# A change to a kernel

A Trainium2 kernel in raw Bass. Each change is traced through the code before it is run; then its result is given, and at the end why.

## The inputs

From the reference program:

~~~python
D_MODEL = 1024
BATCH = 1
SEQ = 256
DEPTH = 2
HEAD_DIM = 64
RET_HEADS = 4
RET_DK = 64
RET_DV = 128
DIL_HEADS = 4
SB_HEADS = 4
MIX_WIDTH = RET_HEADS * RET_DV + DIL_HEADS * HEAD_DIM + SB_HEADS * HEAD_DIM
IN_SIZES = (RET_HEADS * RET_DK, RET_HEADS * RET_DK, RET_HEADS * RET_DV, RET_HEADS * RET_DV,
            DIL_HEADS * HEAD_DIM, DIL_HEADS * HEAD_DIM, DIL_HEADS * HEAD_DIM,
            SB_HEADS * HEAD_DIM, SB_HEADS * HEAD_DIM, SB_HEADS * HEAD_DIM)
IN_WIDTH = sum(IN_SIZES)
D_FF = 2816
BLOCK = 128
RET_CHUNK = 128
WINDOWS = (128, 512, 2048)
DILATIONS = (1, 4, 16)
ROPE_THETA = 10000.0
ALPHA = (2.0 * DEPTH) ** 0.25
BETA = (8.0 * DEPTH) ** -0.25
LN_EPS = 1e-5
GN_EPS = 1e-6
FFN_RES = 0.5
N_MOD = 9
GRID_W = 64
CTX_LEN = 256
N_Q_HEADS = 8
N_KV_HEADS = 2
ATTN_WIDTH = N_Q_HEADS * HEAD_DIM
KV_WIDTH = N_KV_HEADS * HEAD_DIM
Q_BLOCK = 128
POOL_WINDOWS = (2, 4, 8, 16)
N_POOL_GROUPS = 4
POOL_GROUP_DIM = 128
CONV_WIDTH = D_MODEL
CONV_K = 3
def setup_inputs(seed=0):
    out = dict(first_inputs(seed))
    for name, value in second_inputs(seed + 1).items():
        if name != "x":
            out[name + "_2"] = value
    return out
def setup_inputs(seed=0):
    import zlib
    import numpy as np
    out = dict(_drawn_inputs(seed))
    spreads = {}
    factors = {'b_ada': 5.326,
     'ctx_2': 8.0,
     'c_ctx_2': 5.193,
     'b_mod_2': 8.0,
     'q_norm_g_2': 8.0,
     'k_norm_g_2': 8.0,
     'pool_scale_2': 8.0}
    for name, (base, spread) in spreads.items():
        noise = np.random.default_rng([zlib.crc32(name.encode()), seed]).standard_normal(out[name].shape)
        drawn = base * np.exp(spread * noise) if base else spread * noise
        out[name] = __import__('jax').numpy.asarray(drawn.astype(out[name].dtype))
    for name, factor in factors.items():
        out[name] = (out[name] * factor).astype(out[name].dtype)
    return out
~~~

## The kernel

This version passes the check below. Parts that the changes do not touch are left out, as marked.

~~~python
from contextlib import ExitStack
import numpy as np
import concourse.bass as bass
from concourse import mybir
F32 = mybir.dt.float32
R32 = mybir.dt.float32r
ALU = mybir.AluOpType
ACT = mybir.ActivationFunctionType
AX_X = mybir.AxisListType.X
P = 128
S = 256
TT = S // P
D = 1024
KC = D // P
# ... lines 15 to 45 left out
SLOTS = 12
# ... lines 47 to 52 left out
    def at(self, name, inst=0):
        return inst * len(self.names) + self.names.index(name) + 1
    def sig(self, name):
        assert self.names[self.next] == name, (self.names[self.next], name)
        self.next = (self.next + 1) % len(self.names)
        return self.s
# ... lines 59 to 95 left out
    pool = np.zeros((4, S, S))
    for g, w in enumerate((2, 4, 8, 16)):
        for q in range(S):
            lo, hi = max(q - w // 2, 0), min(q + w // 2, S)
            pool[g, lo:hi, q] += 1.0 / (hi - lo)
            pool[g, q, q] -= 1.0
    out["pool"] = pool.reshape(4, TT, P, S).transpose(2, 0, 1, 3).astype(np.float32)
    return out
CONSTS = ("ident", "ones", "later", "strict", "decay", "windows", "closed", "rope1")
CONSTS2 = ("pool", "w_grp", "rope2", "qk_gain", "p_scale", "w_router", "conv_w", "slot_no")
def build(nc, A, out):
    with ExitStack() as ctx:
        def sb(name, shape):
            return ctx.enter_context(nc.sbuf_tensor(name, shape, F32))
        def sem(name):
            return ctx.enter_context(nc.semaphore(name))
        def steps(name, names):
            return Steps(sem(name), names)
        ds = bass.ds
        ctx.enter_context(nc.allow_non_contiguous_dma(reason="modulation rows are read as columns"))
# ... lines 116 to 127 stand in the diff
        first_mod = [W_mod[:, 0, :], W_mod[:, 1, :]] + [W[:, s, :] for s in (6, 7, 3, 4, 5)] + [W_mod[:, 0, :]]
        gate_row = sb("gate_row", [P, D])
        gain_row = sb("gain_row", [P, D])
        att_0 = sb("att_0", [P, D])
        mod_acc = sb("mod_acc", [P, D])
        mod_bias = sb("mod_bias", [P, 256])
        mod_out = sb("mod_out", [P, 256])
        first_row = [mod_out, mod_acc[:, 0:256]]
        cond = sb("cond", [P, JOBS, KC])
        cond_now = sb("cond_now", [P, KC, 32])
        mix_bias = [mod_bias, cond_now[:, :, :].rearrange("p k n -> p (k n)")]
        mix_acc = [mod_acc, att_0, mod_acc, mod_acc, mod_acc]
        cvec = sb("cvec_sb", [P, 2, 3, KC])
        ctx_mod = cvec[:, 0, 0:2, :]
        shift_c = sb("shift_c", [P, KC])
        scale_c = sb("scale_c", [P, KC])
        u_scale = sb("u_scale", [P, KC])
        u_shift = sb("u_shift", [P, KC])
        gain_c = sb("gain_c", [P, KC])
        bias_c = sb("bias_c", [P, KC])
        inv = sb("inv", [P, TT])
        stats = sb("stats", [P, 8, 6])
        mv = sb("mv", [P, 8, 2])
        rstd = sb("rstd", [P, 8])
        neg_max = sb("neg_max", [P, 2, 4])
# ... lines 153 to 159 stand in the diff
            v = of[:, at:at + n]
            names = "abcd"[:len(shape)]
            if len(shape) > 1:
                v = v.rearrange(f"p ({' '.join(names)}) -> p {' '.join(names)}", **dict(zip(names[:-1], shape)))
            return v
        def carve(at, *shape):
            assert at + int(np.prod(shape)) <= SCR, (at, shape)
            return part(scr, at, *shape)
        silu_g = part(att_0, 0, 2, S)
        h_now = part(att_0, 512, 2, S)
        gu_hi = part(parts, 0, 2, 2, KC, P)
        gu_lo = part(parts, 4096, 2, 2, KC, P)
        d_hi = part(parts, 8192, 2, D)
        d_lo = part(parts, 10240, 2, D)
        u_hi = part(parts, 12288, KC, S)
        u_lo = part(parts, 14336, KC, S)
        h_hi = part(parts, 16384, 2, S)
        h_lo = part(parts, 16896, 2, S)
        proj = carve(0, TT, IN_W)
        kT = carve(6144, 6, S)
        att = [part(att_0, 0, 2, 3 * P), y_tok[:, :, 0:3 * P]]
# ... lines 181 to 184 left out
        proj2 = carve(0, TT, MIX2_W)
        ctx_kv = carve(2560, TT, 256)
        kT2 = carve(3072, 512)
        prob = carve(3584, 2, 512)
        probT = carve(4608, 2, 512)
        ctx_uT = carve(5632, KC, S)
        squares = carve(5632, TT, 12 * HD)
        pooledT = part(att_0, 0, 4, S)
        ctx_tok = part(qm[:, 4:12, :].rearrange("p a b -> p (a b)"), 0, TT, D)
        wm0, wm1 = W_mod[:, 0, :], W_mod[:, 1, :]
        pool_c = part(wm0, 0, 4, TT, S)
        bias_late = wm0[:, 0:D]
        w_grp = part(wm1, 0, 4, P)
        rope2 = part(wm1, 512, 2, TT, 32)
        qk_gain = part(wm1, 640, 2, HD)
        p_scale = wm1[:, 768:772]
        routeT = part(wm1, 800, 2, 32)
        slot_no = wm1[:, 880:1008]
        route = part(wm1, 1024, 4, S)
        w_router = part(mod_acc, 0, LAYERS, KC * EXPERTS)
# ... lines 205 to 214 stand in the diff
        e_h = carve(4608, S)
        e_hT = carve(4864, 2, P)
        spare = [wm0, part(qm[:, :, :].rearrange("p a b -> p (a b)"), 0, 2048), tmp[:, :, :].rearrange("p a b -> p (a b)"),
                 uT[:, :, :].rearrange("p a b -> p (a b)")]
        R = carve(5120, D)
        G_now = carve(6144, TT, P)
        GT = carve(6400, S)
        sel = carve(6656, TT, EXPERTS * CAP)
        s_const = sem("constants_loaded")
        s_cvec = sem("conditions_loaded")
        pe_cols = sem("first_columns_in_psum")
        s_const2 = sem("constants2_loaded")
        s_x = sem("x_loaded")
        landed = [sem(f"landed{s}") for s in range(SLOTS)]
        spare_landed = [sem(f"spare_landed{s}") for s in range(SPARE)]
        first_landed = [sem(f"first_mod_landed{c}") for c in range(8)]
        mod_landed = [sem(f"mod_landed{s}") for s in range(2)]
        mod_freed = [sem(f"mod_freed{s}") for s in range(2)]
        bias_landed = sem("mod_bias_landed")
        odd_bias = sem("odd_mixer_bias_landed")
# ... lines 235 to 245 left out
        u_low = sem("uT_low")
# ... lines 247 to 261 left out
        tr_first = sem("uT_first_tile")
        pn_x = sem("x_tok_tiles")
        s_ctx = sem("ctx_loaded")
        ctx_cols = sem("ctx_shift_scale_landed")
        qm_clean = sem("qm_zeroed_again")
        tr_pe = sem("turned_banks")
        tr_act = sem("uT_half_act")
        tr_dve = sem("uT_half_dve")
        s_out = sem("out_stored")
        m_pe = steps("mixer_pe", "p30 p31 p40 p41 p50 qk2 p51 qk3 p00 qk4 qk5 A0 p01 A1 B0 p10 C0 A2 B1 p11 C1 A3 B2 p20 C2 "
                     "qk0 qk1 B3 A4 C3 A5 C4 C5 p21 out".split())
        m_act = steps("mixer_act", "ev30 ev31 ev40 ev41 ev50 qk2 ev51 ev00 qk4 exp0 ev01 ln1 PT0 ev10 exp2 a1 ev11 PT2 ln3 "
                      "ev20 qk0 a3 gn_sqrt ev21 silu_g".split())
        m_dve = steps("mixer_dve", "rot1 qk3 qk5 max0 p0 na1 rot0 lk1 max2 s1 y0 am1 p2 y1 na3 lk3 y2 qk1 s3 r4 am3 r5 y3 "
                      "gn_var y".split())
        m2_pe = steps("mix2_pe", "c0 c1 p00 p01 p10 p11 p02 p12 kT q pool0 pool1 S0 S1 grp0 grp1 T0 S2".split()
                      + sum([([f"T{n + 1}"] if n < 15 else []) + [f"V{n}"] + ([f"S{n + 3}"] if n < 13 else [])
                             for n in range(16)], [])
                      + ["yT0", "yT1", "out"])
        m2_act = steps("mix2_act", "c0 c1 p00 p01 p10 p11 rms p02 p12 kT q e0 e1 grp0 grp1 PT0".split()
# ... lines 282 to 290 stand in the diff
        e_pe = steps("expert_pe", [f"k{k}" for k in range(KC)] + ["gT", "hT"] + [f"d{q}" for q in range(4)] + ["out"])
        e_act = steps("expert_act", ["silu", "hT", "R"])
        e_dve = steps("expert_dve", ["xG", "h", "gT", "R"])
        FFN_TILES = 2 * LAYERS * TILES
        MIXIN_S, MIXOUT_S = (7, 0, 6, 1, 2), (3, 4, 5, 8)
        STEPS = 2 * PAIRS + 1
        LAYER_FILLS = [STEPS + 1] * 3 + [STEPS] * 3 + [3] + [2] * 5
        fills = [LAYERS * n for n in LAYER_FILLS]
        before = {}
        for phase, slots_, units in (("in", MIXIN_S, 1), ("out", MIXOUT_S, 1), ("moe0", range(SLOTS), 2 * EXPERTS),
                                     ("cin", range(SLOTS), 1), ("cout", range(4), 1),
                                     ("moe1", range(SLOTS), 2 * EXPERTS)):
            for s in slots_:
                before[phase, s] = fills[s]
                fills[s] += units - (2 if phase.startswith("moe") and s < SPARE else 0)
        def slot_landed(phase, s):
            return 16 * before[phase, s] + 16 * (2 if phase.startswith("moe") else 1)
        def expert_landed(layer, s, e, first):
            return e * 32 + (slot_landed(f"moe{layer}", s) - (32 if s < SPARE and not first else 0))
        block = ctx.enter_context(nc.Block())
        @block.sync
        def _(sp):
# ... lines 313 to 342 left out
            def step_weights(l, k, parity, j, used, between=lambda: None):
# ... lines 344 to 346 left out
                for n in range(2):
                    src = A[names[n]][ds(l, 1), :, ds(j * STEP, STEP)]
                    sp.dma_start(part(W[:, b + n, :], 0, KC, STEP), src.rearrange("a (k p) n -> p (a k) n", p=P)
                                 ).then_inc(landed[b + n], 16)
# ... lines 351 to 353 left out
                sp.dma_start(part(W[:, b + 2, :], 0, 2, D), src.rearrange("a (k p) n -> p (a k) n", p=P)
                             ).then_inc(landed[b + 2], 16)
# ... lines 356 to 370 left out
            for l in range(LAYERS):
# ... lines 372 to 375 left out
                for u in range(MIX_USES):
# ... lines 377 to 379 left out
                    if u < 2:
                        sp.wait_ge(pn_x, l * 6 + 2)
# ... lines 382 to 386 left out
                    if u < MIX_IN_USES:
                        g, half = MIX_GROUPS[u // 2], u % 2
                        src = A["w_in"][ds(l, 1), 512 * half:512 * half + 512, 512 * g:512 * g + 512]
                        dst = part(W[:, s, :], 0, 4, 512)
                    else:
                        r0 = 256 * (u - MIX_IN_USES)
                        src = A["w_out"][ds(l, 1), r0:r0 + 256, :]
                        dst = part(W[:, s, :], 0, 2, D)
                    sp.dma_start(dst, src.rearrange("a (k p) n -> p (a k) n", p=P)).then_inc(landed[s], 16)
                ffn_stream(l, 1)
            sp.wait_ge(m_pe.s, m_pe.at("out", LAYERS - 1))
            for g in (2, 0, 1, 3, 4):
# ... lines 399 to 402 left out
                sp.dma_start(part(W[:, s, :], 0, KC, 256),
                             A["w_mix_in"][:, 256 * g:256 * g + 256].rearrange("(k p) n -> p k n", p=P)
                             ).then_inc(landed[s], 16)
            def rows_of(w, s, g):
                sp.dma_start(part(W[:, s, :], 0, 2, D), w[256 * g:256 * g + 256, :].rearrange("(k p) n -> p k n", p=P)
                             ).then_inc(landed[s], 16)
# ... lines 409 to 412 left out
            def expert_slot(layer, e, s, into=None, done=None):
                if s < KC:
                    to = W[:, s, :] if into is None else into
                    for n, w in enumerate((A["w_exp_gate"], A["w_exp_up"])):
                        sp.dma_start(to[:, D * n:D * n + D], w[layer, ds(e, 1), P * s:P * s + P, :]
                                     .rearrange("a p n -> p (a n)")).then_inc(landed[s] if done is None else done, 16)
                else:
                    r0 = 256 * (s - KC)
                    sp.dma_start(part(W[:, s, :], 0, 2, D), A["w_exp_down"][layer, ds(e, 1), r0:r0 + 256, :]
                                 .rearrange("a (k p) n -> p (a k) n", p=P)).then_inc(landed[s], 32)
            def slot_use(s):
                return f"k{s}" if s < KC else f"d{s - KC}"
            def expert_stream(layer, first_wait):
# ... lines 426 to 429 left out
                for s in range(SPARE):
                    if s == 2:
                        sp.wait_ge(pn_x, 2 * (6 + 2 * layer) + 4)
# ... lines 433 to 449 left out
            for u in range(12):
                sp.wait_ge(e_pe.s, e_pe.at(slot_use(u), EXPERTS - 1))
                c0 = D * (u % 3) + 256 * (u // 3)
                sp.dma_start(part(W[:, u, :], 0, KC, 256), A["w_conv_in"][:, c0:c0 + 256]
                             .rearrange("(k p) n -> p k n", p=P)).then_inc(landed[u], 16)
            for s in range(4):
                sp.wait_ge(cv_pe.s, cv_pe.at(f"f{2 * (s // 3) + 1}"))
                rows_of(A["w_conv_out"], s, s)
            free = {s: (cv_pe.s, cv_pe.at(f"f{2 * (s // 3) + 1}")) for s in range(4, SLOTS)}
            free |= {s: (cv_pe.s, cv_pe.at("out")) for s in range(4)}
            expert_stream(1, free)
            for t in range(TT):
                sp.wait_ge(pn_x, 2 + 2 * 9 + t + 1)
# ... lines 463 to 465 left out
        def _(pool):
# ... lines 467 to 480 left out
            def gate(s, row, need=None):
                if need is not None:
                    pool.wait_ge(mod_stored, need)
                pool.wait_ge(pn_x, s * 2 + 2)
# ... lines 485 to 505 left out
            pool.memset(qm[:, 0:6, :], 0.0).then_inc(zeroed, 1)
            pool.memset(qm[:, 6:12, :], 0.0).then_inc(zeroed, 1)
# ... lines 508 to 528 left out
            pool.memset(qm[:, 4:8, :], 0.0).then_inc(qm_clean, 1)
# ... lines 530 to 541 left out
        def _(pe):
            ident = K["ident"]
            def mod_quarter(job, done, c, bank=6, first=None):
# ... lines 545 to 553 left out
                for kk in range(2):
                    for q in range(4):
                        ins = pe.matmul(psum[32 * q:32 * q + 32, bank, 0:256], cond_now[:, 2 * c + kk, :],
                                        part(w, 0, 2, D)[:, kk, 256 * q:256 * q + 256],
                                        start=(c == 0 and kk == 0), stop=(c == 3 and kk == 1), skip_group_check=True)
                ins.then_inc(mod_freed[c % 2], 1)
            def mod_sum(job, bank=6, acc=mod_acc):
                pe.wait_ge(mod_freed[1], job * 2 + 2)
                pe.wait_ge(mod_taken, job)
                for q in range(4):
                    ins = pe.matmul(psum[32 * q:32 * q + 32, bank, 0:256], K["ones"][:, 0:32], acc[:, 256 * q:256 * q + 256],
                                    start=True, stop=True, skip_group_check=True)
# ... lines 566 to 575 left out
            def turn_tile(ready, t):
                pe.wait_ge(pn_x, ready)
# ... lines 578 to 582 left out
            def turn_tiles(first):
                for t in range(TT):
                    turn_tile(first + t, t)
# ... lines 586 to 590 left out
            def ffn(l, k):
                f0 = 1 + l * (2 * TILES) + k * TILES
                def gate_up(t, i=0):
# ... lines 594 to 596 left out
                    for g in range(2):
                        for n, (w, u) in enumerate(((gu_hi, u_hi), (gu_lo, u_hi), (gu_hi, u_lo))):
                            if t == 0 and g == 0 and n == 2:
                                pe.wait_ge(u_low, l * 2 + (k + 1))
# ... lines 601 to 605 left out
                def down(t, i=0):
                    pe.wait_ge(lo_d, f0 + i * 4 + (t + 1))
                    pe.wait_ge(dve_h, f0 + i * 4 + (t + 1))
                    for tt in range(TT):
                        for n, (h_, w) in enumerate(((h_hi, d_hi), (h_hi, d_lo), (h_lo, d_hi))):
                            for h in range(2):
                                ins = pe.matmul(psum[:, 2 * tt + h, :], h_[:, t % 2, P * tt:P * tt + P],
                                                w[:, t % 2, 512 * h:512 * h + 512], start=(t == 0 and n == 0),
                                                stop=(t == TILES - 1 and n == 2), skip_group_check=True)
# ... lines 615 to 628 left out
            def times_rows(src, slots, between=lambda: None):
                at = []
                for tt in range(TT):
                    for kc in range(KC):
                        if tt == 0 and kc % 2 == 0:
                            at.append(slots(kc // 2))
                        w = part(W[:, at[kc // 2], :], 0, 2, D)
                        for h in range(2):
                            ins = pe.matmul(psum[:, 2 * tt + h, :], src[:, kc, P * tt:P * tt + P],
                                            w[:, kc % 2, 512 * h:512 * h + 512], start=(kc == 0), stop=(kc == KC - 1),
                                            skip_group_check=True)
# ... lines 640 to 643 left out
            def mixer(l):
                def slot(u):
                    s = MIX_S[u]
                    n = STEPS // 2 + 2 if s < 3 else MIX_S[:u + 1].count(s)
                    pe.wait_ge(landed[s], (l * LAYER_FILLS[s] + n) * 16)
                    return s
                def project(g, t, bank):
                    for kc in range(KC):
                        u = 2 * MIX_GROUPS.index(g) + kc // 4
                        s = slot(u) if kc % 4 == 0 else MIX_S[u]
                        ins = pe.matmul(psum[:, bank, :], uT[:, kc, P * t:P * t + P],
                                        part(W[:, s, :], 0, 4, 512)[:, kc % 4, :], start=(kc == 0), stop=(kc == KC - 1))
# ... lines 656 to 665 left out
                def scores(b):
                    kind, hb = ATT[b]
                    for hh in range(2):
                        q, k_ = qm[:, NH * kind + 2 * hb + hh, :], kT[:, 2 * kind + hb, :]
# ... lines 670 to 677 left out
                def second(b):
# ... lines 679 to 685 left out
                    else:
                        pe.wait_ge(m_dve.s, m_dve.at(f"lk{b}", l))
                        for hh in range(2):
                            lk = stb_z[:, hh, :]
                            pe.matmul(bk[:, hh, 0:3 * P], K["later"][:, :], lk, start=True, stop=False, skip_group_check=True)
                            ins = pe.matmul(bk[:, hh, P:S], K["ones"][:, :], lk[:, S:3 * P], start=False, stop=True,
                                            skip_group_check=True)
# ... lines 693 to 774 left out
                times_rows(uT, lambda u: slot(MIX_IN_USES + u), lambda: row_sum(4)).then_inc(m_pe.sig("out"), 1)
# ... lines 776 to 785 left out
            for l in range(LAYERS):
                turn_tiles(6 * l + 1)
                turned(l * 4)
                ffn(l, 0)
                turn_tiles(6 * l + 3)
                turned(l * 4 + 1)
                mixer(l)
                turn_tiles(6 * l + 5)
# ... lines 794 to 797 left out
            def in_slot(phase, s):
                pe.wait_ge(landed[s], slot_landed(phase, s))
                return s
            for t in range(TT):
                turn_tile(13 + t, t)
                s = in_slot("in", MIXIN_S[2]) if t == 0 else MIXIN_S[2]
                if t == 0:
                    pe.wait_ge(pn_var, 11)
                for kc in range(KC):
                    ins = pe.matmul(psum[:, t, 0:256], ctx_uT[:, kc, P * t:P * t + P], part(W[:, s, :], 0, KC, 256)[:, kc, :],
# ... lines 808 to 810 left out
            for t, b in ((0, 0), (0, 1), (1, 0), (1, 1), (0, 2), (1, 2)):
                if t == 0 and b < 2:
                    pe.wait_ge(m2_act.s, m2_act.at(f"c{b}"))
                for n, g in enumerate(((0, 1), (2,), (3, 4))[b]):
                    s = in_slot("in", MIXIN_S[g]) if t == 0 else MIXIN_S[g]
                    for kc in range(KC):
                        ins = pe.matmul(psum[:, 3 * t + b, 256 * n:256 * n + 256], uT[:, kc, P * t:P * t + P],
                                        part(W[:, s, :], 0, KC, 256)[:, kc, :], start=(kc == 0), stop=(kc == KC - 1))
# ... lines 819 to 838 left out
            def qk2(n):
                h, t = n // 2, n % 2
                pe.matmul(psum[:, 4 + n % 2, :], qm[:, 2 * (h % 4) + h // 4, P * t:P * t + P], kT2[:, :],
# ... lines 842 to 879 left out
            times_rows(uT, lambda u: in_slot("out", MIXOUT_S[u])).then_inc(m2_pe.sig("out"), 1)
            def experts(layer):
                for t in range(TT):
                    for kc in range(KC):
                        ins = pe.matmul(psum[:, 4, EXPERTS * t:EXPERTS * t + EXPERTS], uT[:, kc, P * t:P * t + P],
# ... lines 885 to 903 left out
                def expert(e, first, extra=False):
                    E = e + EXPERTS * layer
                    pe.wait_ge(e_dve.s, e_dve.at("xG", E))
                    for kc in range(KC):
# ... lines 908 to 910 left out
                        else:
                            pe.wait_ge(landed[kc], expert_landed(layer, kc, e, first))
                            w = part(W[:, kc, :], 0, 2, 4, 256)
                        for q in range(4):
                            ins = pe.matmul(psum[32 * q:32 * q + 32, 4, :].rearrange("p (g n) -> p g n", g=2),
                                            xe_now[:, kc, :], w[:, :, q, :], start=(kc == 0), stop=(kc == KC - 1),
                                            skip_group_check=True)
# ... lines 918 to 934 left out
                    for c in range(KC):
                        s = KC + c // 2
                        if c % 2 == 0:
                            pe.wait_ge(landed[s], expert_landed(layer, s, e, first))
                        for q in range(4):
                            ins = pe.matmul(psum[32 * q:32 * q + 32, 6, 0:256], e_hT[:, c % 2, 32 * (c // 2):32 * (c // 2) + 32],
                                            part(W[:, s, :], 0, 2, D)[:, c % 2, 256 * q:256 * q + 256],
                                            start=(c == 0), stop=(c == KC - 1), skip_group_check=True)
                        if c % 2:
                            ins.then_inc(e_pe.sig(f"d{c // 2}"), 1)
                    pe.wait_ge(e_act.s, e_act.at("R", E))
                    pe.wait_ge(e_dve.s, e_dve.at("R", E))
                    if first:
                        pe.wait_ge(r_act.s, r_act.at("s6", layer))
                        pe.wait_ge(r_dve.s, r_dve.at("s7", layer))
                    for tt in range(TT):
                        for h in range(2):
                            ins = pe.matmul(psum[:, 2 * tt + h, :], GT[:, P * tt:P * tt + P], R[:, 512 * h:512 * h + 512],
                                            start=first, stop=True, skip_group_check=True)
                    ins.then_inc(e_pe.sig("out"), 1)
                expert(0, True)
                expert(1, False, True)
                with pe.Fori(2, EXPERTS) as e:
                    expert(e, False)
            turn_tiles(15)
            turned(10)
            experts(0)
            turn_tiles(17)
            turned(11)
# ... lines 964 to 977 stand in the diff
            turn_tiles(19)
            turned(12)
            experts(1)
        @block.scalar
        def _(act):
            copy = ACT.Identity
            def mod_row(job, row=mod_out):
                act.wait_ge(mod_taken, job + 1)
                act.dma_start(mod_rows[ds(job, 1), :].rearrange("a (h n) -> (a h) n", h=4), row[0:97:32, :]
                              ).then_inc(mod_stored, 16)
            def turn(inst):
                for b in range(2):
                    act.wait_ge(tr_pe, inst * 4 + (b + 1))
                    for q in range(2):
                        ins = act.activation(uT[:, 2 * b + q, :], psum[:, 4 + b, S * q:S * q + S], copy)
                ins.then_inc(tr_act, 1)
            def turn_tiles(inst, s, split=False):
                act.wait_ge(tr_pe, inst * 4 + 3)
                for kc in range(KC // 2):
                    src = psum[:, 6, P * kc:P * kc + P]
                    ins = act.activation(uT[:, kc, P:S], src, copy, bias=u_shift[:, kc:kc + 1], scale=u_scale[:, kc:kc + 1])
                if split:
                    act.drain()
                    ins = act.activation(u_hi[:, 0:4, :], uT[:, 0:4, :], copy)
                ins.then_inc(tr_act, 1)
            def turn_first(inst, s):
                act.wait_ge(cols_ready, s + 1)
                for kc in range(KC):
# ... lines 1006 to 1008 left out
                    ins = act.activation(uT[:, kc, 0:P], src, copy, bias=u_shift[:, kc:kc + 1], scale=u_scale[:, kc:kc + 1])
# ... lines 1010 to 1013 left out
            def norm_turn(s, inst, split=False):
                root(s - 1, 0)
                turn_first(inst, s)
                root(s - 1, 1)
                turn_tiles(inst, s, split)
# ... lines 1019 to 1022 left out
            def high_gate_up(l, k, t, i=0):
                f0 = 1 + l * (2 * TILES) + k * TILES
                b, n = weights(l, k, t, i)
                if t % 2 == 0:
                    act.wait_ge(landed[b], n)
                    act.wait_ge(landed[b + 1], n)
                act.wait_ge(pe_gu, f0 + i * 4 + (t - 1) if t else max(f0 - 1, 1))
                for g in range(2):
                    ins = act.activation(gu_hi[:, t % 2, g, :, :],
                                         part(W[:, b + g, :], 0, KC, STEP)[:, :, P * (t % 2):P * (t % 2) + P], copy)
                ins.then_inc(hi_gu, 1)
            def ffn(l, k, then=None):
                f0 = 1 + l * (2 * TILES) + k * TILES
                def high_down(t, i=0):
                    b, n = weights(l, k, t, i)
                    if t % 2 == 0:
                        act.wait_ge(landed[b + 2], n)
                    act.wait_ge(pe_down, f0 + i * 4 + (t - 1) if t else f0)
                    act.activation(d_hi[:, t % 2, :], part(W[:, b + 2, :], 0, 2, D)[:, t % 2, :], copy
# ... lines 1042 to 1062 left out
            def mixer(l):
                def evacuate(g, t, bank):
                    act.wait_ge(m_pe.s, m_pe.at(f"p{g}{t}", l))
                    act.activation(proj[:, t, 512 * g:512 * g + 512], psum[:, bank, :], copy).then_inc(m_act.sig(f"ev{g}{t}"), 1)
                def row_out(n):
                    mod_row(l * JOBS_LAYER + (FIRST_JOBS + PAIRS + n))
                def heads(g, bank):
# ... lines 1070 to 1072 left out
                    for hh in range(2):
                        rows_ = slice(64 * hh, 64 * hh + 64)
                        act.activation(qm[rows_, NH * kind + 2 * hb + hh, :], bk[rows_, 0:S], copy)
                    act.activation(kT[:, 2 * kind + hb, :], bk[:, S:2 * S], copy).then_inc(m_act.sig(f"qk{g}"), 1)
# ... lines 1077 to 1088 left out
                def p_turned(b):
                    act.wait_ge(m_pe.s, m_pe.at(f"B{b}", l))
                    act.activation(dil_pT, psum[:, 4 + 2 * (b % 2):6 + 2 * (b % 2), 0:3 * P], copy
# ... lines 1092 to 1134 left out
            for l in range(LAYERS):
                if l == 0:
                    turn_first(0, 0)
                    turn_tiles(0, 0, split=True)
                    for t in range(2):
                        high_gate_up(0, 0, t)
                else:
                    norm_turn(3, 4, split=True)
                ffn(l, 0)
                norm_turn(3 * l + 1, 4 * l + 1)
# ... lines 1145 to 1147 left out
                norm_turn(3 * l + 2, 4 * l + 3, split=True)
# ... lines 1149 to 1151 left out
            act.activation(ctx_mod[:, 1, :], ctx_mod[:, 1, :], copy, bias=K["ones"][:, 0:1])
            act.drain()
            for b in range(4):
# ... lines 1155 to 1157 left out
                for q in range(2):
                    kc = 2 * b + q
                    ins = act.activation(ctx_uT[:, kc, :], psum[:, 4 + b, S * q:S * q + S], copy, bias=ctx_mod[:, 0, kc:kc + 1],
# ... lines 1161 to 1164 left out
            turn_tiles(9, 6)
            for t in range(TT):
                act.wait_ge(m2_pe.s, m2_pe.at(f"c{t}"))
                act.activation(ctx_kv[:, t, :], psum[:, t, 0:256], copy).then_inc(m2_act.sig(f"c{t}"), 1)
            def columns_out(t, b):
                c, w = ((0, 512), (512, 256), (768, 512))[b]
                act.wait_ge(m2_pe.s, m2_pe.at(f"p{t}{b}"))
                act.activation(proj2[:, t, c:c + w], psum[:, 3 * t + b, 0:w], copy).then_inc(m2_act.sig(f"p{t}{b}"), 1)
# ... lines 1173 to 1180 left out
            act.activation(kT2[:, :], psum[:, 4, :], copy).then_inc(m2_act.sig("kT"), 1)
            act.wait_ge(m2_pe.s, m2_pe.at("q"))
            act.wait_ge(qm_clean, 1)
            for j in (2, 3):
                for g in range(2):
                    rows_ = slice(64 * g, 64 * g + 64)
                    ins = act.activation(qm[rows_, 2 * j + g, :], psum[rows_, 6, S * (j % 2):S * (j % 2) + S], copy)
# ... lines 1188 to 1193 left out
            for n in range(16):
                if n < 15:
                    exp2(n + 1)
                if n == 0:
                    for i in range(2):
                        act.wait_ge(m2_pe.s, m2_pe.at(f"grp{i}"))
                        for g in (2 * i, 2 * i + 1):
                            ins = act.activation(uT[:, 4 + g, :], psum[:, 2 + i, S * (g % 2):S * (g % 2) + S], copy, scale=p_scale[:, g:g + 1])
                        ins.then_inc(m2_act.sig(f"grp{i}"), 1)
                act.wait_ge(m2_pe.s, m2_pe.at(f"T{n}"))
                act.activation(probT[:, n % 2, :], psum[:, 6 + n % 2, :], copy).then_inc(m2_act.sig(f"PT{n}"), 1)
            act.wait_ge(m2_pe.s, m2_pe.at("yT0"))
            act.activation(uT[:, 0:2, :], part(psum[:, 4, :], 0, 2, S), copy).then_inc(m2_act.sig("yT0"), 1)
            def experts(layer):
# ... lines 1208 to 1212 left out
                for kc in (0, 2, 4, 6):
                    act.wait_ge(r_pe.s, r_pe.at(f"g{kc}", layer))
                    act.activation(xeT[:, kc, 0:P], psum[:, kc, 0:P], copy, bias=u_shift[:, kc:kc + 1], scale=u_scale[:, kc:kc + 1]
                                   ).then_inc(r_act.sig(f"g{kc}"), 1)
                def expert(e, first):
                    E = e + EXPERTS * layer
                    act.wait_ge(e_pe.s, e_pe.at("k7", E))
                    act.activation(e_silu[:, :], psum[:, 4, 0:256], ACT.Silu).then_inc(e_act.sig("silu"), 1)
                    if first:
                        for kc in (0, 2, 4, 6):
                            act.wait_ge(r_pe.s, r_pe.at(f"s{kc}", layer))
                            act.activation(xeT[:, kc, P:4 * P], psum[:, kc % 4, 0:3 * P], copy, bias=u_shift[:, kc:kc + 1],
                                           scale=u_scale[:, kc:kc + 1]).then_inc(r_act.sig(f"s{kc}"), 1)
                    act.wait_ge(e_pe.s, e_pe.at("hT", E))
                    act.activation(e_hT[:, :, :], part(psum[:, 5, :], 0, 4, P)[:, 0:2, :], copy).then_inc(e_act.sig("hT"), 1)
                    act.wait_ge(e_pe.s, e_pe.at("d3", E))
                    for q in range(2):
                        ins = act.activation(R[32 * q:32 * q + 32, 256 * q:256 * q + 256], psum[32 * q:32 * q + 32, 6, 0:256], copy)
                    ins.then_inc(e_act.sig("R"), 1)
                expert(0, True)
                with act.Fori(1, EXPERTS) as e:
# ... lines 1234 to 1241 stand in the diff
                bk = psum[:, 4 + 2 * (fb % 2), :]
                act.activation(conv_c[:, fb % 2, :], bk[:, S:2 * S], copy)
                act.activation(conv_b[:, fb % 2, :], bk[:, 0:S], copy).then_inc(cv_act.sig(f"f{fb}"), 1)
            norm_turn(9, 12)
            experts(1)
            for t in range(TT):
                root(9, t)
        @block.vector
        def _(dve):
            mul, add, sub = ALU.mult, ALU.add, ALU.subtract
            def mod_blocks(job, done, b0, b1, acc=mod_acc):
                for b in range(b0, b1):
                    c, kk = b // 2, b % 2
                    if b:
                        dve.drain()
                    if kk == 0 or b == b0:
                        dve.wait_ge(mod_landed[c % 2], job * 32 + 16 * (c // 2 + 1 - 2 * FIRST_JOBS))
                    w = part(W_mod[:, c % 2, :], 0, 2, D)[:, kk, :]
                    col = cond[:, ds(job, 1), b:b + 1].rearrange("p a k -> p (a k)")
# ... lines 1261 to 1290 left out
            def turn(inst):
                for b in (2, 3):
                    dve.wait_ge(tr_pe, inst * 4 + (b + 1))
                    for q in range(2):
                        ins = dve.tensor_copy(uT[:, 2 * b + q, :], psum[:, 4 + b, S * q:S * q + S])
                ins.then_inc(tr_dve, 1)
            def turn_tiles(inst, split=False):
                dve.wait_ge(tr_pe, inst * 4 + 4)
                for kc in range(KC // 2, KC):
                    src = psum[:, 7, P * (kc % 4):P * (kc % 4) + P]
                    ins = dve.tensor_scalar(uT[:, kc, P:S], src, u_scale[:, kc:kc + 1], u_shift[:, kc:kc + 1], mul, add)
                if split:
                    dve.wait_ge(tr_first, 1 + UT_TURNS.index(inst))
                    dve.drain()
                    ins = dve.tensor_copy(u_hi[:, 4:8, :], uT[:, 4:8, :])
                ins.then_inc(tr_dve, 1)
                if split:
                    dve.drain()
                    for h in (1, 0):
                        if h == 0:
                            dve.wait_ge(tr_act, inst + 2)
                        ks = slice(4 * h, 4 * h + 4)
                        ins = dve.tensor_tensor(u_lo[:, ks, :], uT[:, ks, :], u_hi[:, ks, :].bitcast(F32), sub)
                    ins.then_inc(u_low, 1)
# ... lines 1315 to 1324 left out
            def norm(s, summed, alpha, res, eps, last=False):
# ... lines 1326 to 1345 left out
                def scaled(t):
                    dve.wait_ge(pn_sqrt, 2 * s + t + 1)
                    dve.reciprocal(inv[:, t:t + 1], rstd[:, t:t + 1])
                    if last:
                        dve.scalar_tensor_tensor(tmp[:, t, :], tmp[:, t, :], mv[:, t, 0:1], gain_row[:, :], sub, mul)
                        dve.drain()
                        dve.scalar_tensor_tensor(x_tok[:, t, :], tmp[:, t, :], inv[:, t:t + 1], bias_late[:, :], mul, add
                                                 ).then_inc(pn_x, 1)
                    else:
                        dve.drain()
                        dve.tensor_scalar(x_tok[:, t, :], tmp[:, t, :], mv[:, t, 0:1], inv[:, t:t + 1], sub, mul).then_inc(pn_x, 1)
# ... lines 1357 to 1362 left out
            def low_gate_up(l, k, t, i=0):
# ... lines 1364 to 1367 left out
                for g in range(2):
                    ins = dve.tensor_tensor(gu_lo[:, t % 2, g, :, :],
                                            part(W[:, b + g, :], 0, KC, STEP)[:, :, P * (t % 2):P * (t % 2) + P],
                                            gu_hi[:, t % 2, g, :, :].bitcast(F32), sub)
                ins.then_inc(lo_gu, 1)
            def ffn(l, k, then=None):
                f0 = 1 + l * (2 * TILES) + k * TILES
                s = 3 * l + 2 * k
                def low_down(t, i=0):
# ... lines 1377 to 1379 left out
                    dve.tensor_tensor(d_lo[:, t % 2, :], part(W[:, b + 2, :], 0, 2, D)[:, t % 2, :],
                                      d_hi[:, t % 2, :].bitcast(F32), sub).then_inc(lo_d, 1)
                def hidden(t, i=0):
# ... lines 1383 to 1390 left out
                    dve.tensor_tensor(lo, h_, hi.bitcast(F32), sub).then_inc(dve_h, 1)
# ... lines 1392 to 1414 left out
            def rotate(l, kind, table):
                for t in range(TT):
# ... lines 1417 to 1426 left out
                    dve.tensor_tensor(x4[:, :, 0, :], a4[:, :, 0, :], b4[:, :, 0, :], sub)
# ... lines 1428 to 1432 left out
            def mixer(l):
# ... lines 1434 to 1440 left out
                def heads(g, bank):
# ... lines 1442 to 1444 left out
                    for hh in range(2):
                        rows_ = slice(64 * hh, 64 * hh + 64)
                        dve.tensor_copy(qm[rows_, NH * kind + 2 * hb + hh, :], bk[rows_, 0:S])
# ... lines 1448 to 1488 left out
                def keeps(b):
                    dve.wait_ge(m_act.s, m_act.at(f"ln{b}", l))
                    dve.scalar_tensor_tensor(att[b % 2], stb_z, 0.0, stb_l, ALU.min, sub)
                    dve.drain()
                    dve.tensor_tensor(stb_z, att[b % 2], stb_z, sub)
# ... lines 1494 to 1558 left out
                for t in range(TT):
                    for h in range(NH):
                        n = NH * t + h
                        dve.tensor_scalar(y_tok[:, t, RDV * h:RDV * h + RDV], psum[:, t, RDV * h:RDV * h + RDV],
                                          mv[:, n, 0:1], rstd[:, n:n + 1], sub, mul)
# ... lines 1564 to 1581 left out
            dve.engine_nop().then_inc(pn_x, 2)
            dve.wait_ge(mod_stored, 16 * FIRST_JOBS)
            for l in range(LAYERS):
                s = 3 * l
                turn_tiles(4 * l, split=True)
# ... lines 1587 to 1592 left out
                turn_tiles(4 * l + 1)
# ... lines 1594 to 1601 left out
                turn_tiles(4 * l + 3, split=True)
# ... lines 1603 to 1607 left out
            turn_tiles(9)
# ... lines 1609 to 1631 left out
            for t in range(TT):
# ... lines 1633 to 1641 left out
                dve.tensor_tensor(x[:, :, :, 0], a[:, :, :, 0], b[:, :, :, 0], sub)
# ... lines 1643 to 1645 left out
            for j in (0, 1):
                for g in range(2):
                    rows_ = slice(64 * g, 64 * g + 64)
                    ins = dve.tensor_copy(qm[rows_, 2 * j + g, :], psum[rows_, 5, S * j:S * j + S])
# ... lines 1650 to 1667 left out
            dve.tensor_copy(uT[:, 2:4, :], part(psum[:, 5, :], 0, 2, S)).then_inc(m2_dve.sig("yT1"), 1)
# ... lines 1669 to 1719 left out
                    dve.tensor_tensor(e_h[:, :], e_silu[:, :], psum[:, 4, 256:512], mul).then_inc(e_dve.sig("h"), 1)
                    dve.wait_ge(e_pe.s, e_pe.at("gT", E))
                    dve.tensor_copy(GT[:, :], psum[:, 7, 0:S]).then_inc(e_dve.sig("gT"), 1)
                    if first:
                        for kc in (1, 3, 5, 7):
                            dve.wait_ge(r_pe.s, r_pe.at(f"s{kc}", layer))
                            dve.tensor_scalar(xeT[:, kc, P:4 * P], psum[:, kc % 4, 0:3 * P], u_scale[:, kc:kc + 1],
                                              u_shift[:, kc:kc + 1], mul, add).then_inc(r_dve.sig(f"s{kc}"), 1)
                        dve.wait_ge(r_act.s, r_act.at("s6", layer))
                        dve.drain()
                        times_gain(7 + 2 * layer)
                    dve.wait_ge(e_pe.s, e_pe.at("d3", E))
                    for q in (2, 3):
                        ins = dve.tensor_copy(R[32 * q:32 * q + 32, 256 * q:256 * q + 256], psum[32 * q:32 * q + 32, 6, 0:256])
                    ins.then_inc(e_dve.sig("R"), 1)
                expert(0, True)
                plus_bias(7 + 2 * layer)
                with dve.Fori(1, EXPERTS) as e:
                    expert(e, False)
            turn_tiles(10)
# ... lines 1740 to 1751 stand in the diff
                dve.tensor_scalar(conv_z[:, q, :], conv_s[:, q, 0:S], conv_w[:, fb, 0:1], None, mul)
                for j in (1, 2):
                    dve.drain()
                    dve.scalar_tensor_tensor(conv_z[:, q, :], conv_s[:, q, j:j + S], conv_w[:, fb, j:j + 1], conv_z[:, q, :], mul, add)
                dve.drain()
                dve.tensor_tensor(conv_yT[:, fb, :], conv_z[:, q, :], conv_b[:, q, :], mul).then_inc(cv_dve.sig(f"f{fb}"), 1)
            plus_bias(8)
            columns(9, (tr_act, 13))
            norm(8, ((acc_t0, 8), (cv_pe.s, cv_pe.at("out"))), ALPHA, None, NORM_EPS)
            turn_tiles(12)
            experts(1)
            norm(9, ((e_pe.s, e_pe.at("out", 2 * EXPERTS - 1)),) * 2, ALPHA, None, NORM_EPS, last=True)
def kernel(**inputs):
    import concourse.bacc as bacc
    from concourse.bass_utils import run_bass_kernel_spmd as run
    def cols(v):
        v = np.asarray(v)
        return np.ascontiguousarray(np.moveaxis(v.reshape(v.shape[:-1] + (KC, P)), -1, 0))
    g = {k: np.asarray(v) for k, v in inputs.items()}
    a = {n: g[n] for n in ("ffn1_w_gate", "ffn1_w_up", "ffn1_w_down", "w_in", "w_out",
# ... lines 1772 to 1799 left out
~~~

## The check

Each version is built for the chip and then run in the instruction-level simulator with its race detector on. The run must end, and the outputs must be finite and agree with the reference within bounds. A version can fail by a data race, a semaphore race, a deadlock, NaN or inf, wrong values, a read of memory that it has not written, or a refusal by the build. The simulator fills memory that was never written with NaN and refuses most reads of bytes that still belong to an earlier tile.

## Change 1, to the kernel above

~~~diff
--- before.py
+++ after.py
@@ -116,12 +116,15 @@
         mod_rows = nc.dram_tensor("mod_rows", [JOBS, D], F32, kind="Internal").ap()
         SCR = 7680
         with nc.sbuf_tensor("below_parts", [P, 8, 2048], F32):
-            with nc.sbuf_tensor("parts", [P, 17408], R32) as parts:
-                pass
+            with nc.sbuf_tensor("parts", [P, 19968], R32) as parts:
+                with nc.sbuf_tensor("below_rounded", [P, 2048], F32):
+                    with nc.sbuf_tensor("rounded", [P, 3, D], R32) as rounded:
+                        pass
         W = sb("W", [P, SLOTS, 2048])
         tmp = sb("tmp", [P, TT, D])
         scr = sb("scr", [P, SCR])
         W_mod = sb("W_mod", [P, 2, 2048])
+        qm = sb("qm", [P, 12, S])
         x_tok = sb("x_tok", [P, TT, D])
         uT = sb("uT", [P, KC, S])
         y_tok = tmp
@@ -153,7 +156,6 @@
         den = sb("den", [P, 16])
         key_max = sb("key_max", [P, 16])
         K = {n: sb("k_" + n, list(A[n].shape)) for n in CONSTS}
-        qm = sb("qm", [P, 12, S])
         psum = ctx.enter_context(nc.psum_tensor("psum", [P, 8, 512], F32))
         def part(of, at, *shape):
             n = int(np.prod(shape))
@@ -205,10 +207,14 @@
         conv_w = part(mod_acc, 256, KC, 3)
         top8 = mod_acc[:, 300:308]
         conv_s = carve(0, 2, S + 2)
-        conv_b = carve(600, 2, S)
-        conv_c = carve(1200, 2, S)
-        conv_z = carve(1800, 2, S)
-        conv_yT = carve(3000, KC, S)
+        conv_b = carve(516, 2, S)
+        conv_c = carve(1028, 2, S)
+        conv_z = part(att_0, 0, 2, S)
+        conv_yT = uT
+        conv_hi = [part(parts, at, KC, P) for at in (17920, 18944, 16384, 8192, 9216)]
+        conv_lo = [part(rounded[:, n, :], 0, KC, P) for n in range(3)]
+        def conv_weight(fb, n):
+            return part(W[:, 3 * (fb // 2) + n, :], 0, KC, 2 * P)[:, :, P * (fb % 2):P * (fb % 2) + P]
         xeT = carve(0, KC, EXPERTS * CAP)
         xe_now = carve(4096, KC, CAP)
         e_silu = carve(4352, S)
@@ -282,9 +288,11 @@
                        + sum([([f"e{n + 1}"] if n < 15 else []) + [f"PT{n}"] for n in range(1, 16)], []) + ["yT0"])
         m2_dve = steps("mix2_dve", ["sq", "rope", "q", "pool0", "pool1"] + [f"max{n}" for n in range(16)]
                        + ["y", "yT1"])
-        cv_pe = steps("conv_pe", [f"f{fb}" for fb in range(KC)] + ["out"])
+        cv_pe = steps("conv_pe", sum([[f"f{fb}a", f"f{fb}"] for fb in range(KC)], []) + ["out"])
         cv_act = steps("conv_act", [f"f{fb}" for fb in range(KC)])
         cv_dve = steps("conv_dve", [f"f{fb}" for fb in range(KC)])
+        conv_high = sem("conv_weights_high")
+        conv_low = sem("conv_weights_low")
         r_pe = steps("router_pe", ["logits", "affT", "slotT"] + [f"g{k}" for k in range(KC)] + [f"s{k}" for k in range(KC)])
         r_act = steps("router_act", ["exp"] + [f"{a}{k}" for a in "gs" for k in (0, 2, 4, 6)])
         r_dve = steps("router_dve", ["max", "aff", "slot", "sel"] + [f"{a}{k}" for a in "gs" for k in (1, 3, 5, 7)])
@@ -964,14 +972,23 @@
             for fb in range(KC):
                 if fb >= 2:
                     pe.wait_ge(cv_dve.s, cv_dve.at(f"f{fb - 2}"))
-                for n in range(3):
-                    s = 3 * (fb // 2) + n
-                    if fb % 2 == 0:
-                        in_slot("cin", s)
+                for n, p in ([(n, p) for p in range(3) for n in range(3)] if fb == 0 else
+                             [(n, p) for n in range(3) for p in range(3)]):
+                    at = 3 * fb + n
+                    if p == 0:
+                        pe.wait_ge(conv_high, at + 1)
+                    if p == 1 and at == 0:
+                        pe.wait_ge(u_low, 5)
+                    if p == 2:
+                        pe.wait_ge(conv_low, at + 1)
+                    w = conv_lo[n] if p == 2 else conv_hi[at % 5]
+                    u = u_lo if p == 1 else u_hi
                     o = psum[:, 4 + 2 * (fb % 2) + n // 2, S * (n % 2):S * (n % 2) + S]
                     for kc in range(KC):
-                        ins = pe.matmul(o, part(W[:, s, :], 0, KC, 256)[:, kc, P * (fb % 2):P * (fb % 2) + P], uT[:, kc, :],
-                                        start=(kc == 0), stop=(kc == KC - 1))
+                        ins = pe.matmul(o, w[:, kc, :], u[:, kc, :], start=(n != 1 and p == 0 and kc == 0),
+                                        stop=(p == 2 and kc == KC - 1), skip_group_check=True)
+                    if (n, p) == (0, 2):
+                        ins.then_inc(cv_pe.sig(f"f{fb}a"), 1)
                 ins.then_inc(cv_pe.sig(f"f{fb}"), 1)
             pe.wait_ge(cv_dve.s, cv_dve.at("f7"))
             times_rows(conv_yT, lambda u: in_slot("cout", u)).then_inc(cv_pe.sig("out"), 1)
@@ -1234,8 +1251,23 @@
                     expert(e, False)
             norm_turn(7, 10)
             experts(0)
-            norm_turn(8, 11)
+            def conv_rounded(fb, n):
+                at = 3 * fb + n
+                if fb % 2 == 0:
+                    s = 3 * (fb // 2) + n
+                    act.wait_ge(landed[s], slot_landed("cin", s))
+                if at == 3:
+                    act.wait_ge(pn_x, 18)
+                if at >= 5:
+                    act.wait_ge(cv_pe.s, cv_pe.at(f"f{(at - 5) // 3}a" if (at - 5) % 3 == 0 else f"f{(at - 5) // 3}"))
+                act.activation(conv_hi[at % 5], conv_weight(fb, n), copy).then_inc(conv_high, 1)
+            for n in range(3):
+                conv_rounded(0, n)
+            norm_turn(8, 11, split=True)
             for fb in range(KC):
+                if fb < KC - 1:
+                    for n in range(3):
+                        conv_rounded(fb + 1, n)
                 act.wait_ge(cv_pe.s, cv_pe.at(f"f{fb}"))
                 if fb >= 2:
                     act.wait_ge(cv_dve.s, cv_dve.at(f"f{fb - 2}"))
@@ -1740,12 +1772,23 @@
             experts(0)
             columns(8)
             norm(7, ((e_pe.s, e_pe.at("out", EXPERTS - 1)),) * 2, ALPHA, None, NORM_EPS)
-            turn_tiles(11)
+            def conv_rest(fb, n):
+                dve.wait_ge(conv_high, 3 * fb + n + 1)
+                if fb:
+                    dve.wait_ge(cv_pe.s, cv_pe.at(f"f{fb - 1}" if n else f"f{fb - 1}a"))
+                dve.tensor_tensor(conv_lo[n], conv_weight(fb, n), conv_hi[(3 * fb + n) % 5].bitcast(F32), sub
+                                  ).then_inc(conv_low, 1)
+            turn_tiles(11, split=True)
+            for n in range(3):
+                conv_rest(0, n)
             times_gain(8)
             dve.memset(conv_s[:, :, 0:S + 2:S + 1], 0.0)
             dve.drain()
             for fb in range(KC):
                 q = fb % 2
+                if fb < KC - 1:
+                    for n in range(3):
+                        conv_rest(fb + 1, n)
                 dve.wait_ge(cv_act.s, cv_act.at(f"f{fb}"))
                 dve.tensor_tensor(conv_s[:, q, 1:S + 1], conv_c[:, q, :], psum[:, 5 + 2 * q, 0:S], mul)
                 dve.drain()
~~~

### Trace

1. Hunks in order.
 - Scratch: `parts` grows from 17408 to 19968 words. A new `rounded` [P, 3, D] and a spacer appear. `qm` moves to directly after `W_mod`.
 - Conv buffers: `conv_b` and `conv_c` move inside `scr`, `conv_z` goes to `att_0`, and `conv_yT` becomes `uT`. `conv_hi` has five places in `parts`, `conv_lo` has three in `rounded`, and `conv_weight` is a view of W slots.
 - Steps: `cv_pe` gains `f{fb}a`. `conv_high` and `conv_low` are new semaphores.
 - PE: three products per projection (hi·hi, hi·lo, lo·hi), with new starts and waits, in banks 4 to 7.
 - ACT: `conv_rounded` runs three times before `norm_turn(8, 11, split=True)`, then three per trip.
 - DVE: `conv_rest`, a split turn, and one batch ahead in the loop.

2. Addresses, taking scoped tensors as stacked from the same base.
 - `below_parts` is 65536 bytes. `parts` is 79872 bytes, so it covers 65536 to 145408. The spacer reaches 153600 and `rounded` reaches 165888.
 - The live tensors are W 0 to 98304, `tmp` to 106496, `scr` (30720) to 137216, `W_mod` (16384) to 153600, and `qm` (12288) to 165888.
 - `rounded` is therefore exactly `qm`. In `parts` words, 0 to 8191 are W slots 8 to 11, 8192 to 10239 are `tmp`, 10240 to 17919 are `scr`, and 17920 to 19967 are `wm0`.
 - The live tensors keep their total size, because `qm` only moved.

3. Places of the conv buffers.
 - `conv_hi[0]` and `conv_hi[1]` are the halves of `wm0`. `conv_hi[3]` and `conv_hi[4]` are the halves of `tmp`. `conv_hi[2]` is at 16384, that is `scr` words 6144 to 7167.
 - `u_hi` is `scr` 2048 to 4095 and `u_lo` is 4096 to 6143.
 - `conv_s` is 0 to 515, `conv_b` 516 to 1027, and `conv_c` 1028 to 1539. Within the conv phase nothing overlaps.

4. Does the PE see correct starts in PSUM?
 - n = 0 and n = 1 share a bank, and n = 2 has the next one. `start=(n != 1 and p == 0 and kc == 0)` clears the shared bank once, before n = 1 writes.
 - The Trainium skill's PSUM page says a matmul without the start flag overwrites where the bit is clear and adds where it is set. So n = 1 starts by overwriting and then adds.
 - For fb = 0 the order is p outer. n = 0 starts, n = 1 follows in its own columns, n = 2 starts in another bank, and no second start hits bank 4. For later fb all of n = 0 runs first, again with one start. The sums hold.

5. Do the ring counts of `conv_hi` hold?
 - at = 5 (fb 1, n 2) reuses place 0 and waits for `f0a`, signalled after (n, p) = (0, 2). That is the last PE read of place 0, and `conv_low` 1 put the DVE read of it earlier.
 - at = 6 and at = 7 wait for `f0`. at = 8 waits for `f1a`. The last, at = 23, reuses at = 18 and waits for `f6a`. Every former reader is covered.

6. Can these waits close a cycle?
 - ACT issues at 3 and 4, then at 5 after `f0a`. `f0a` needs `conv_high` 3, `conv_low` 1 and `u_low` 5, none of which depends on at 5.
 - DVE's `conv_rest(1, 0)` needs `f0a`, and `conv_rest(1, 1)` needs `f0`. PE fb 1 needs `conv_low` 4 to 6, which come after `f0`.
 - In the middle, PE fb 2 waits for DVE `f0`, which DVE produces after `conv_rest(1, *)` and ACT's `f0`. ACT's at 8 needs only `f1a`. No cycle appears. In the last trip neither engine prepares a batch.

7. The split turn.
 - Earlier splits are instances 0, 3, 4 and 7, so instance 11 makes `u_low` 5, the value PE waits for.
 - DVE's `tr_act` wait is 11 + 2 = 13, matching `columns(9, (tr_act, 13))`.
 - `UT_TURNS` and the increment of `tr_first` stand in lines left out.
 - `conv_yT = uT` is written only after DVE's own `u_lo` reads and the wait on ACT's rounding. The PE conv loop no longer reads `uT`.

8. Do the early writes into `conv_hi[0..2]` meet old readers? ACT calls `conv_rounded(0, n)` directly after `experts(0)`, before `norm_turn`. For at = 0, 1 and 2 the only wait is `landed[s]` at `slot_landed("cin", s)`.
 - SP issues those loads after `e_pe.at(slot_use(u), EXPERTS - 1)`, that is k0, k1 and k2 of expert 15. They can land long before expert 15's end.
 - `wm0` serves as a spare slot. The choice of spare is in omitted lines, but `expert(1, False, True)` alone has `extra`, so its reads end with expert 1.

9. `conv_hi[2]` is `scr` 6144 to 7167. The expert phase places `G_now = carve(6144, TT, P)`, `GT = carve(6400, S)` and `sel = carve(6656, ...)` there, so `GT` at 6400 to 6655 lies wholly inside.
 - The last reader of `GT` is PE's `pe.matmul(psum[:, 2 * tt + h, :], GT[:, P * tt:P * tt + P], R[...])`. It is issued after `pe.wait_ge(e_act.s, e_act.at("R", E))` and signals `e_pe` "out".
 - For expert 15, ACT waits for d3, copies its quarters of `R` and increments "R". Its next instructions are the three roundings. Those wait for slots 0, 1 and 2, and the third writes over `GT`.

10. Does anything order that third write after "out" of expert 15?
 - ACT's last PE wait is d3, which precedes the matmuls. `landed[2]` follows k2, also earlier. The `pn_x` 18 wait is under `if at == 3`, and the DVE wait on `e_pe.at("out", EXPERTS - 1)` inside `norm(7, ...)` reaches ACT only through `norm_turn`, which comes later.
 - The skill's overview page says engines run in parallel and meet only through semaphores. PE's read and ACT's write of words 6400 to 6655 are unordered. If the write wins, the expert sum is also wrong, but the race comes first.

11. Remaining places.
 - at = 3 and 4 overwrite `tmp`, and `pn_x` 18 is 2 + 2·8, the end of norm 7.
 - `conv_lo` in `qm` is first written by DVE after norm 7, when expert 1's spare read is over.
 - Layer 1's spare loads into `wm0` and `qm` need `cv_pe` "out" first. Those lines are left out, so that point stays open.
 - SP reuses W slots 0 to 2 after `f1`, which follows both roundings through `conv_high` and `conv_low`.

12. Weighing: the starts, the ring and the split turn close. The unordered pair on `GT` exists on every schedule, since no semaphore chain joins it, and it comes before the conv phase proper. The forecast is a data race between ACT's third rounding and PE's last expert output matmuls. The main doubt is whether a hidden line orders them.

Verdict before the run: it fails with a data race (chance of passing: 12 in 100).

### Result

The version failed with a data race.

~~~text
RaceCondition: Single-core race (core 0)
WRITE(parts) without proper synchronization with prior op READ(scr) which is PE instruction #7614, but this WRITE is only synchronized with PE instructions through #7612.
Prior Instruction I-4528 :  PE Matmult out=[dt.float32@psum_set+512:[[4096, 128], [1, 512]]] in=[dt.float32@scr_set+5632:[[7680, 128], [1, 512]], dt.float32@scr_set+6400:[[7680, 128], [1, 128]]] start_tensor_calc=False stop_tensor_calc=True tile_size=(128, 128) tile_position=(0, 0) 
Current Instruction I-6494 : ACT Activation wait:S[landed2]>=896 out=[dt.float32r@parts_set+16384:[[19968, 128], [1, 1024]]] in=[dt.float32@W_set+4096:[[24576, 128], [256, 8], [1, 128]], 0, 1, 0] func=ActivationFunctionType.Identity  update:S[conv_weights_high]++1
~~~

## Trying a fix

Steps 9 and 10 found it: the message's READ at scr 6400 and 5632 is `GT` with the second half of `R`; the WRITE at parts 16384 is `conv_hi[2]`. The third rounding needs expert 15's "out", which orders both `tt` readers.

~~~diff
--- before.py
+++ after.py
@@ -1257,4 +1257,6 @@
                     s = 3 * (fb // 2) + n
                     act.wait_ge(landed[s], slot_landed("cin", s))
+                if at == 2:
+                    act.wait_ge(e_pe.s, e_pe.at("out", EXPERTS - 1))
                 if at == 3:
                     act.wait_ge(pn_x, 18)
~~~

"out" follows every read of `GT`, and through PE's earlier waits also the uses of `G_now` and `sel`. It cannot deadlock: ACT has already given "R" for expert 15, and the other inputs of "out" do not need the rounding. No count or space changes. The first two places, in `wm0`, need no such wait. What remains is a second fault in the conv phase, hidden by this one, most likely in left-out lines on `UT_TURNS` or the spare loads. Chance of passing: 80 in 100.

The patched version passed the check.

The pass confirms that the new wait for "out" orders the pair, and no second fault showed; the patched version was not run on a chip. It cures the fault: "out" is the first signal printed after the last read of `GT`. It gives up only the overlap of the third rounding with those matmuls. A wait before the `for n in range(3)` loop would also order the pair, but would hold all three roundings. That the try covers `G_now` and `sel` too, and that the two places in `wm0` need no such wait, rests partly on left-out lines.

## Why change 1 failed

Engines meet only through semaphores, so one engine's write to bytes that another engine reads must come after a signal that covers their last read. The rule comes from the Trainium skill's overview page, which calls unsynchronised access to the same memory a real hazard.

Before the change, ACT entered the conv phase through `norm_turn(8, 11)`, which follows DVE's `norm(7, ...)` and its wait for "out". A chip is exposed too; how often the write would win is not run.

The trace in hindsight. Steps 8 to 10 decided it and name the very pair in the message.

Step 6 is false in "ACT's at 8 needs only `f1a`". There fb = 2 and n = 2, so `if fb % 2 == 0` adds a wait for `landed[5]`. The load behind it waits for `k5` of expert 15, so no cycle follows. The same step is also false in saying that `conv_low` 4 to 6 come after `f0`: `conv_low` 4 comes from `conv_rest(1, 0)`, which waits only for `f0a` on PE's side, so only 5 and 6 need `f0`. That closes no cycle either.

Step 5 is false in calling (n, p) = (0, 2) the last PE read of place 0. With p = 2 PE reads `conv_lo[0]`, and its last read of `conv_hi[0]` for fb = 0 is at (0, 1). `f0a` comes after both, so the wait still covers the place.

The failing run settles the main doubt of step 12: no hidden line orders the pair. The run of the patched version raised nothing on the points that step 7 (`UT_TURNS`, the increment of `tr_first`) and step 11 (layer 1's spare loads) left on unprinted lines.

To carry over. When a change places a buffer in scratch through an aliased tensor and writes it before the old phase has ended, convert its range to the words of the live tensor. Then check that the writer's waits, directly or through other engines, put the write after the last read and the last write of every buffer in that range.
